# A change to a kernel

A Trainium2 kernel in Tile for eight cores. Each change is traced through the code before it is run; then its result is given, and at the end why.

## The inputs

From the reference program:

~~~python
D_MODEL = 1024
BATCH = 1
SEQ = 512
DEPTH = 2
CHUNK = 64
LEFT_CHUNKS = 8
BAND = (LEFT_CHUNKS + 1) * CHUNK
N_AB_LAYERS = (DEPTH + 1) // 2
N_C_LAYERS = DEPTH // 2
A_HEADS = 8
A_HEAD_DIM = 64
A_WIDTH = A_HEADS * A_HEAD_DIM
REL_CLIP = 128
B_HEADS = 8
B_HEAD_SIZE = 64
B_WIDTH = B_HEADS * B_HEAD_SIZE
W_LORA = 64
A_LORA = 64
G_LORA = 128
V_LORA = 32
DECAY_SCALE = 0.606531
GN_EPS = 64e-5
B_COLS = 3 * B_WIDTH + W_LORA + A_LORA + G_LORA
B_SPLITS = (B_WIDTH, 2 * B_WIDTH, 3 * B_WIDTH, 3 * B_WIDTH + W_LORA, 3 * B_WIDTH + W_LORA + A_LORA)
AB_IN_COLS = 3 * A_WIDTH + B_COLS
AB_MIX_WIDTH = A_WIDTH + B_WIDTH
D_RNN = 1280
C_BLOCKS = 10
C_BLOCK_W = D_RNN // C_BLOCKS
CONV_W = 4
RG_C = 8.0
D_FF = 2816
NORM_EPS = 1e-6
NEG_INF = -1e30
kernel_name = 'hybrid_chunked_attn_rwkv7_rglru_macaron'
_first_inputs = setup_float32
_narrow_inputs = setup_float32
~~~

The reference program's inputs, by name, type and shape, before any split over the cores:

~~~text
x: bfloat16 [1, 512, 1024]
norm_ffn: bfloat16 [2, 2, 1024]
ffn_w_gate: bfloat16 [2, 2, 1024, 2816]
ffn_w_up: bfloat16 [2, 2, 1024, 2816]
ffn_w_down: bfloat16 [2, 2, 2816, 1024]
norm_mix: bfloat16 [2, 1024]
ab_w_in: bfloat16 [1, 1024, 3328]
ab_w_out: bfloat16 [1, 1024, 1024]
att_rel_bias: bfloat16 [1, 8, 257]
rwkv_mu: bfloat16 [1, 1792]
rwkv_w0: bfloat16 [1, 512]
rwkv_w_up: bfloat16 [1, 64, 512]
rwkv_a0: bfloat16 [1, 512]
rwkv_a_up: bfloat16 [1, 64, 512]
rwkv_g_up: bfloat16 [1, 128, 512]
rwkv_k_k: bfloat16 [1, 512]
rwkv_k_a: bfloat16 [1, 512]
rwkv_r_k: bfloat16 [1, 8, 64]
rwkv_ln_w: bfloat16 [1, 512]
rwkv_ln_b: bfloat16 [1, 512]
rwkv_v0: bfloat16 [0, 512]
rwkv_v_down: bfloat16 [0, 512, 32]
rwkv_v_up: bfloat16 [0, 32, 512]
c_w_in: bfloat16 [1, 1024, 2560]
c_conv_w: bfloat16 [1, 4, 1280]
c_conv_b: bfloat16 [1, 1280]
c_wa: bfloat16 [1, 10, 128, 128]
c_ba: bfloat16 [1, 1280]
c_wx: bfloat16 [1, 10, 128, 128]
c_bx: bfloat16 [1, 1280]
c_lambda: bfloat16 [1, 1280]
c_w_out: bfloat16 [1, 1280, 1024]
norm_final: bfloat16 [1024]
~~~

## The kernel

This version passes the check below.

~~~python
import math
import concourse.bass as bass
from concourse import mybir
BF = mybir.dt.bfloat16
F32 = mybir.dt.float32
I32 = mybir.dt.int32
ALU = mybir.AluOpType
ACTF = mybir.ActivationFunctionType
AX = mybir.AxisListType
GROUPS = [list(range(8))]
CORES = ("core_a", "core_b", "hbm")
HT = 256
DECAY = 0.606531
MAGIC = 1597463007.0
NEG = -1e30
EPS_HI = 9.98377799987793e-07
GELU_C = 0.7978845608028654
def input_shard_spec():
    return {
        "ffn_w_gate": (None, None, None, CORES),
        "ffn_w_up": (None, None, None, CORES),
        "ffn_w_down": (None, None, CORES, None),
        "att_rel_bias": (None, CORES, None),
        "rwkv_w0": (None, CORES),
        "rwkv_w_up": (None, None, CORES),
        "rwkv_a0": (None, CORES),
        "rwkv_a_up": (None, None, CORES),
        "rwkv_g_up": (None, None, CORES),
        "rwkv_k_k": (None, CORES),
        "rwkv_k_a": (None, CORES),
        "rwkv_r_k": (None, CORES, None),
        "rwkv_ln_w": (None, CORES),
        "rwkv_ln_b": (None, CORES),
    }
def kernel(tc, ins, outs):
    nc = tc.nc
    V, S, P, PE, SP = nc.vector, nc.scalar, nc.gpsimd, nc.tensor, nc.sync
    out = outs[0]
    x = ins["x"]
    dbg = globals().get("DBG")
    from contextlib import ExitStack
    with ExitStack() as es:
        const = es.enter_context(tc.sbuf_pool(name="const", bufs=1))
        wts = es.enter_context(tc.sbuf_pool(name="wts", bufs=1))
        act = es.enter_context(tc.sbuf_pool(name="act", bufs=1))
        ps = es.enter_context(tc.psum_pool(name="ps", bufs=2))
        dram = es.enter_context(tc.tile_pool(name="dram", bufs=1, space=bass.MemoryType.DRAM))
        nps = [0]
        def bank(tag, shape, dt=F32):
            nps[0] += 1
            return ps.tile(shape, dt, tag=tag, name=f"ps{nps[0]}")
        pid = SP.partition_id()
        pidv = V.partition_id()
        wg, wu, wd = {}, {}, {}
        def load_ffn(f):
            l, i = divmod(f, 2)
            g = wts.tile([128, 8, 352], BF, tag="wg", name=f"wg{f}", bufs=3)
            u = wts.tile([128, 8, 352], BF, tag="wu", name=f"wu{f}", bufs=3)
            d = wts.tile([128, 3, 1024], BF, tag="wd", name=f"wd{f}", bufs=3)
            SP.dma_start(out=g[:], in_=ins["ffn_w_gate"][l, i].rearrange("(k p) c -> p k c", p=128))
            SP.dma_start(out=u[:], in_=ins["ffn_w_up"][l, i].rearrange("(k p) c -> p k c", p=128))
            SP.dma_start(out=d[:, 0:2, :], in_=ins["ffn_w_down"][l, i, 0:256].rearrange("(k p) c -> p k c", p=128))
            SP.dma_start(out=d[0:96, 2, :], in_=ins["ffn_w_down"][l, i, 256:352])
            wg[f], wu[f], wd[f] = g, u, d
        own = const.tile([64, 1024], BF, name="own")
        SP.dma_start(out=own[0:32, :], in_=x[0, bass.ds(pid * 32, 32), :])
        SP.dma_start(out=own[32:64, :], in_=x[0, bass.ds(pid * 32 + HT, 32), :])
        nrow = const.tile([56, 128], BF, name="nrow")
        S.dma_start(out=nrow[0:32, :], in_=ins["norm_ffn"].rearrange("a b (k p) -> (a b k) p", p=128))
        S.dma_start(out=nrow[32:48, :], in_=ins["norm_mix"].rearrange("a (k p) -> (a k) p", p=128))
        S.dma_start(out=nrow[48:56, :], in_=ins["norm_final"].rearrange("(k p) -> k p", p=128))
        load_ffn(0)
        prA = const.tile([16, 128], BF, name="prA")
        P.memset(prA[:], 0.0)
        prC = const.tile([16, 128], BF, name="prC")
        P.memset(prC[:], 0.0)
        h64 = pid * 64
        mu = ins["rwkv_mu"]
        def prow(r, c, n, src, rows=1):
            t, r = (prA, r) if r < 11 else (prC, r - 11)
            SP.dma_start(out=t[r:r + rows, c:c + n], in_=src)
        prow(0, 64, 64, mu[0:1, bass.ds(h64 + 1024, 64)])
        prow(1, 0, 64, mu[0:1, bass.ds(h64 + 512, 64)])
        prow(1, 64, 64, mu[0:1, bass.ds(h64, 64)])
        prow(2, 0, 128, mu[0, 1536:1792].rearrange("(a b) -> a b", a=2), 2)
        prow(4, 0, 64, ins["rwkv_w0"][:])
        prow(5, 0, 64, ins["rwkv_a0"][:])
        prow(6, 0, 64, ins["rwkv_k_k"][:])
        prow(7, 0, 64, ins["rwkv_k_a"][:])
        prow(8, 0, 64, ins["rwkv_r_k"][0])
        prow(9, 64, 64, ins["rwkv_ln_w"][:])
        prow(10, 64, 64, ins["rwkv_ln_b"][:])
        hrel = dram.tile([640], BF, name="hrel")
        rel = ins["att_rel_bias"]
        SP.dma_start(out=hrel[0:256], in_=rel[0, 0, 1:257])
        SP.dma_start(out=hrel[256:640].unsqueeze(1), in_=rel[0, 0, 256:257].unsqueeze(0).to_broadcast([384, 1]))
        mixw = wts.tile([128, 8192], BF, tag="mixw", name="mixw")
        wab = mixw[:, 0:5120].rearrange("p (k c) -> p k c", k=8)
        abin = ins["ab_w_in"]
        for n, base in ((0, 2048), (1, 1536), (4, 1024), (5, 2560), (8, 0), (9, 512)):
            SP.dma_start(
                out=wab[:, :, n * 64:(n + 1) * 64],
                in_=abin[0, :, bass.ds(h64 + base, 64)].rearrange("(k p) c -> p k c", p=128),
            )
        SP.dma_start(out=wab[:, :, 128:256], in_=abin[0, :, 3072:3200].rearrange("(k p) c -> p k c", p=128))
        SP.dma_start(out=wab[:, :, 384:512], in_=abin[0, :, 3200:3328].rearrange("(k p) c -> p k c", p=128))
        wz = wts.tile([128, 2, 64], BF, name="wz")
        P.memset(wz[:], 0.0)
        SP.dma_start(out=wz[0:64, 0, :], in_=ins["rwkv_w_up"][0])
        SP.dma_start(out=wz[64:128, 1, :], in_=ins["rwkv_a_up"][0])
        gup = wts.tile([128, 64], BF, name="gup")
        SP.dma_start(out=gup[:], in_=ins["rwkv_g_up"][0])
        wrev = const.tile([128, 512], BF, name="wrev")
        hap = hrel[0:128]
        SP.dma_start(out=wrev[:], in_=bass.AP(tensor=hap.tensor, offset=hap.offset, ap=[[1, 128], [1, 512]]))
        wo = mixw[:, 5120:6144]
        SP.dma_start(out=wo[0:64, :], in_=ins["ab_w_out"][0, bass.ds(h64, 64), :])
        SP.dma_start(out=wo[64:128, :], in_=ins["ab_w_out"][0, bass.ds(h64 + 512, 64), :])
        load_ffn(1)
        load_ffn(2)
        q4 = SP.snap(pid // 4)
        b2 = SP.snap(pid * 32 + 1024)
        b2f = SP.snap(q4 * 128 + 1024)
        b1 = SP.snap(pid * 128)
        prow(11, 0, 128, ins["c_conv_w"][0, :, bass.ds(b1, 128)], 4)
        prow(15, 0, 128, ins["c_conv_w"][0, :, bass.ds(b2f, 128)], 4)
        prow(19, 0, 128, ins["c_conv_b"][0:1, bass.ds(b1, 128)])
        prow(20, 0, 128, ins["c_conv_b"][0:1, bass.ds(b2f, 128)])
        prow(21, 0, 128, ins["c_ba"][0:1, bass.ds(b1, 128)])
        prow(22, 0, 128, ins["c_bx"][0:1, bass.ds(b1, 128)])
        prow(23, 0, 128, ins["c_lambda"][0:1, bass.ds(b1, 128)])
        prow(24, 0, 32, ins["c_ba"][0:1, bass.ds(b2, 32)])
        prow(24, 32, 32, ins["c_bx"][0:1, bass.ds(b2, 32)])
        prow(25, 0, 32, ins["c_lambda"][0:1, bass.ds(b2, 32)])
        wc = wts.tile([128, 8, 416], BF, name="wc")
        cin = ins["c_w_in"]
        def wcol(c, n, off):
            SP.dma_start(out=wc[:, :, c:c + n], in_=cin[0, :, bass.ds(off, n)].rearrange("(k p) c -> p k c", p=128))
        wcol(0, 128, pid * 128 + 1280)
        wcol(128, 128, q4 * 128 + 2304)
        wcol(256, 128, b1)
        wcol(384, 32, b2)
        wax = wts.tile([128, 2, 128], BF, name="wax")
        SP.dma_start(out=wax[:, 0, :], in_=ins["c_wa"][0, bass.ds(pid, 1)].rearrange("a c d -> (a c) d"))
        SP.dma_start(out=wax[:, 1, :], in_=ins["c_wx"][0, bass.ds(pid, 1)].rearrange("a c d -> (a c) d"))
        wax2f = wts.tile([128, 2, 128], BF, name="wax2f")
        SP.dma_start(out=wax2f[:, 0, :], in_=ins["c_wa"][0, bass.ds(q4 + 8, 1)].rearrange("a c d -> (a c) d"))
        SP.dma_start(out=wax2f[:, 1, :], in_=ins["c_wx"][0, bass.ds(q4 + 8, 1)].rearrange("a c d -> (a c) d"))
        wco = wts.tile([128, 2, 1024], BF, name="wco")
        SP.dma_start(out=wco[:, 0, :], in_=ins["c_w_out"][0, bass.ds(b1, 128), :])
        SP.dma_start(out=wco[0:32, 1, :], in_=ins["c_w_out"][0, bass.ds(b2, 32), :])
        load_ffn(3)
        ident = const.tile([128, 128], BF, name="ident")
        P.memset(ident[:], 1.0)
        P.affine_select(out=ident[:], in_=ident[:], compare_op=ALU.is_equal, fill=0.0, base=0,
                        pattern=[[-1, 128]], channel_multiplier=1)
        onesn = const.tile([128, 128], BF, name="onesn")
        V.memset(onesn[:], 1.0 / 1024)
        epsr = const.tile([1, 64], BF, name="epsr")
        V.memset(epsr[:, 0:32], EPS_HI)
        V.memset(epsr[:, 32:64], 1e-6 - EPS_HI)
        ones1 = const.tile([128, 128], BF, name="ones1")
        V.memset(ones1[:], 1.0)
        onesm = const.tile([128, 64], BF, name="onesm")
        V.memset(onesm[:], 1.0 / 64)
        gT = const.tile([128, 7, 8], F32, name="gT")
        pA = const.tile([128, 16], F32, name="pA")
        pC = const.tile([128, 16], F32, name="pC")
        omu = const.tile([128, 4], F32, name="omu")
        hb = const.tile([128, 8], F32, name="hb")
        biasc = const.tile([128, 4], F32, name="biasc")
        V.memset(biasc[:, 0:1], math.log(0.5))
        msk = const.tile([128, 5, 128], BF, name="msk")
        cmask = const.tile([128, 2, 64], BF, name="cmask")
        rst = const.tile([64, 4, 64], BF, name="rst")
        wb = const.tile([128, 512], BF, name="wb")
        lam = const.tile([128, 4, 2], F32, name="lam")
        cc = const.tile([128, 2, 2], F32, name="cc")
        sel = const.tile([128, 32], BF, name="sel")
        wax2 = wts.tile([128, 2, 32], BF, name="wax2")
        xr = [const.tile([128, 256], F32, name=f"xr{h}") for h in range(2)]
        def pc(r, lo=0, hi=128):
            return pA[lo:hi, r:r + 1] if r < 11 else pC[lo:hi, r - 11:r - 10]
        def setup_ab():
            for n, (val, strict, cm) in enumerate(((-1.0, True, 1), (-1.0, True, -1), (1.0, False, -1), (1.0, True, -1), (1.0, False, -1))):
                P.memset(msk[:, n, :], val)
                P.affine_select(out=msk[:, n, :], in_=msk[:, n, :], compare_op=ALU.is_gt if strict else ALU.is_ge,
                                fill=0.0, base=0, pattern=[[-cm, 128]], channel_multiplier=cm)
                if cm == 1:
                    P.memset(msk[64:128, n, 0:64], 0.0)
                else:
                    P.memset(msk[0:64, n, 64:128], 0.0)
            P.memset(cmask[:], 0.0)
            P.memset(cmask[0:64, 0, :], 1.0)
            P.memset(cmask[64:128, 1, :], 1.0)
            P.memset(rst[:], 1.0)
            P.memset(rst[:, :, 0:1], 0.0)
            P.memset(wrev[0:64, 0:64], NEG)
            V.tensor_copy(wb[:], wrev[:, ::-1])
            pp = bank("dn", [128, 16], BF)
            PE.transpose(pp[:], prA[:], ident[0:16, 0:16])
            V.tensor_copy(pA[:], pp[:])
            V.tensor_scalar(omu[:], pA[:, 0:4], -1.0, 1.0, ALU.mult, ALU.add)
            V.tensor_scalar_mul(hb[:, 0:2], pA[:, 4:6], 0.5)
            V.tensor_scalar_mul(hb[:, 5:6], pA[:, 7:8], 0.5)
            V.tensor_scalar(hb[:, 6:7], pA[:, 7:8], -0.5, 1.0, ALU.mult, ALU.add)
        def setup_c():
            pp = bank("dn", [128, 16], BF)
            PE.transpose(pp[:], prC[:], ident[0:16, 0:16])
            V.tensor_copy(pC[:], pp[:])
            V.tensor_scalar_mul(hb[:, 2:4], pC[:, 10:12], 0.5)
            V.tensor_scalar_mul(hb[:, 4:5], pC[:, 13:14], 0.5)
            for n, r in enumerate((12, 14)):
                V.tensor_copy(lam[:, 0, n:n + 1], pC[:, r:r + 1])
            S.activation(lam[:, 1, :], lam[:, 0, :], ACTF.Abs)
            S.activation(lam[:, 1, :], lam[:, 1, :], ACTF.Exp, scale=-1.0)
            S.activation(lam[:, 1, :], lam[:, 1, :], ACTF.Ln, bias=1.0)
            V.tensor_scalar(lam[:, 2, :], lam[:, 0, :], -1.0, 0.0, ALU.mult, ALU.max)
            V.tensor_add(lam[:, 1, :], lam[:, 1, :], lam[:, 2, :])
            V.tensor_scalar_mul(cc[:, 0, :], lam[:, 1, :], -8.0)
            V.tensor_scalar_mul(cc[:, 1, :], lam[:, 1, :], -4.0)
            q4v = V.snap((pidv % 4) * 32)
            V.tensor_copy(sel[:], ident[:, bass.ds(q4v, 32)])
            V.tensor_copy(wax2[:], wax2f[:, :, bass.ds(q4v, 32)])
        def rsqrt(y, m, t, q):
            V.tensor_scalar(y.bitcast(I32), m.bitcast(I32), -0.5, MAGIC, ALU.mult, ALU.add)
            V.tensor_mul(t, m, y)
            V.tensor_mul(t, t, y)
            V.tensor_scalar(q, t, 0.375, -1.25, ALU.mult, ALU.add)
            V.tensor_mul(q, q, t)
            V.scalar_tensor_tensor(y, q, 1.875, y, ALU.add, ALU.mult)
        def exchange(dst, src, stream, **pat):
            with tc.collective(replica_groups=GROUPS, shared_outs=[dst], sems=1, stream=stream) as c:
                (recv,) = c.sems
                inc = c.remote_dma_broadcast_einops(dst, src, remote_sem=recv, **pat)
                c.wait_inc(recv, inc, acquire=[dst], expected_ns=2200)
        def gather(h, src):
            dst = act.tile([128, 8, 256], BF, name=f"xn_{h}", bufs=2)
            exchange(dst[:], src[:], f"ag{h}", repeat="R p f -> S p R f")
            return dst
        def reduce_piece(h, p, snd, f):
            rv = act.tile([128, 8, 128], BF, name=f"rv_{h}{p}")
            exchange(rv[:], snd[:].rearrange("p s k t -> p s (k t)"), f"rs{h}{p}", rearrange="R p S f -> S p R f")
            t1 = act.tile([128, 4, 128], BF, name=f"ra_{h}")
            V.tensor_add(t1[:], rv[:, 0:4, :], rv[:, 4:8, :])
            t2 = act.tile([128, 2, 128], BF, name=f"rb_{h}")
            V.tensor_add(t2[:], t1[:, 0:2, :], t1[:, 2:4, :])
            t3 = act.tile([128, 128], F32, name=f"rc_{h}")
            V.tensor_add(t3[:], t2[:, 0, :], t2[:, 1, :])
            xs = xr[h][:, p * 128:(p + 1) * 128]
            V.scalar_tensor_tensor(xs, t3[:], f, xs, ALU.mult, ALU.add)
        def square(h, sq, xg, p, gi):
            c = slice(p * 128, (p + 1) * 128)
            S.activation(sq[:, c], xr[h][:, c], ACTF.Square)
            V.tensor_mul(xg[:, 4 * p:4 * p + 4, :], xr[h][:, c].rearrange("p (k t) -> p k t", k=4),
                         gT[:, gi, 4 * p:4 * p + 4].unsqueeze(2).to_broadcast([128, 4, 32]))
        def normed(h, sq, xg):
            mp = bank("dn", [128, 32])
            PE.matmul(mp[:], ones1[0:1, :], epsr[:, 0:32], start=True, stop=False)
            PE.matmul(mp[:], ones1[0:1, :], epsr[:, 32:64], start=False, stop=False)
            for k in range(8):
                PE.matmul(mp[:], onesn[:], sq[:, k * 32:(k + 1) * 32], start=False, stop=(k == 7))
            y = act.tile([128, 32], F32, name=f"rstd_{h}")
            ta = act.tile([128, 32], F32, name=f"rta_{h}")
            tb = act.tile([128, 32], F32, name=f"rtb_{h}")
            rsqrt(y[:], mp[:], ta[:], tb[:])
            xn = act.tile([128, 256], BF, name=f"xns_{h}")
            V.tensor_mul(xn[:].rearrange("p (k t) -> p k t", k=8), xg[:],
                         y[:].unsqueeze(1).to_broadcast([128, 8, 32]))
            return xn
        def normalise(h, gi):
            sq = act.tile([128, 256], BF, name=f"sq_{h}")
            xg = act.tile([128, 8, 32], F32, name=f"xg_{h}")
            return sq, xg
        def project_out(h, parts, f, gi, cost):
            sq, xg = normalise(h, gi)
            for p in range(2):
                snd = act.tile([128, 8, 4, 32], BF, name=f"snd_{h}{p}")
                for k2 in range(2):
                    o = bank("dn", [128, 2, 256])
                    for q in range(2):
                        ko = 4 * p + 2 * k2 + q
                        for n, (w, r) in enumerate(parts):
                            PE.matmul(o[:, q, :], w(ko), r, start=(n == 0), stop=(n == len(parts) - 1))
                    S.copy(snd[:, :, 2 * k2:2 * k2 + 2, :].rearrange("p s k t -> p k s t"),
                           o[:].rearrange("p k (s t) -> p k s t", s=8))
                reduce_piece(h, p, snd, f)
                square(h, sq, xg, p, gi)
                yield cost / 2, (0.0 if p == 0 else 4.6)
            xn = normed(h, sq, xg)
            yield 0.4, 0.0
            return xn
        def rhs_of(xnv, k):
            return xnv[:].rearrange("p r (k t) -> p r k t", k=8)[:, :, k, :]
        MT = (128, 128, 96)
        def ffn(f, h, xnv, gi):
            hT = act.tile([128, 3, 256], BF, name=f"hT_{h}")
            for m in range(3):
                w = MT[m]
                gu = bank("gu", [128, 2, 256])
                for i, wm in enumerate((wg[f], wu[f])):
                    for k in range(8):
                        PE.matmul(gu[0:w, i, :], wm[:, k, m * 128:m * 128 + w], rhs_of(xnv, k), start=(k == 0), stop=(k == 7))
                th = act.tile([128, 256], F32, name=f"sth_{h}", bufs=2)
                S.activation(th[0:w], gu[0:w, 0, :], ACTF.Tanh, scale=0.5)
                s = act.tile([128, 256], F32, name=f"sil_{h}", bufs=2)
                V.scalar_tensor_tensor(s[0:w], th[0:w], 1.0, gu[0:w, 0, :], ALU.add, ALU.mult)
                V.tensor_mul(hT[0:w, m, :], s[0:w], gu[0:w, 1, :])
                yield 2.1, (0.0 if m < 2 else 1.2)
            return (yield from project_out(h, [
                (lambda ko, m=m: wd[f][0:MT[m], m, ko * 128:(ko + 1) * 128], hT[0:MT[m], m, :]) for m in range(3)],
                0.25, gi, 3.2))
        raw = const.tile([128, 4, 513], BF, name="raw")
        V.memset(raw[:, :, 0:1], 0.0)
        kTa = const.tile([64, 512], BF, name="kTa")
        vnat = const.tile([128, 4, 128], BF, name="vnat")
        st0 = const.tile([64, 64], BF, name="st0")
        V.memset(st0[:], 0.0)
        state = [st0]
        MU = (1, 2, 0, 3)
        def proj(xnv, w, o, c, n):
            for k in range(8):
                PE.matmul(o, w[:, k, c:c + n], rhs_of(xnv, k), start=(k == 0), stop=(k == 7))
        def mixer_ab(h, xnv, gi):
            t0 = h * HT
            hi = slice(64, 128)
            sh = []
            for i in range(2):
                o = bank("gu", [128, 2, 256])
                for q in range(2):
                    proj(xnv, wab, o[:, q, :], (2 * i + q) * 128, 128)
                S.copy(raw[:, 2 * i:2 * i + 2, 1 + t0:1 + t0 + HT], o[:])
                for q in range(2):
                    n = 2 * i + q
                    m = MU[n]
                    prev = raw[:, n, t0:t0 + HT]
                    sc = act.tile([128, 256], BF, name=f"sc{n}")
                    S.mul(sc[:], o[:, q, :], omu[:, m:m + 1])
                    if n == 0:
                        kS = act.tile([64, 256], BF, name="kS")
                        V.scalar_tensor_tensor(kS[:], prev[0:64], pc(m, 0, 64), sc[0:64], ALU.mult, ALU.add)
                        rS = act.tile([64, 256], BF, name="rS")
                        V.scalar_tensor_tensor(rS[:], prev[64:128], pc(m, 64, 128), sc[64:128], ALU.mult, ALU.add)
                        sh.append(None)
                    else:
                        s = act.tile([128, 256], BF, name=f"sh{n}", bufs=2)
                        V.scalar_tensor_tensor(s[:], prev, pc(m), sc[:], ALU.mult, ALU.add)
                        sh.append(s)
                if i == 0:
                    S.activation(sh[1][0:64], sh[1][0:64], ACTF.Tanh)
                    sqk = act.tile([64, 256], BF, name="sqk")
                    S.activation(sqk[:], kS[:], ACTF.Square, scale=pc(6, 0, 64))
                yield 2.1, 0.0
            _, l4, v2, gd = sh
            zp = bank("dn", [64, 2, 256])
            PE.matmul(zp[:, 0, :], wz[:, 0, :], l4[:])
            PE.matmul(zp[:, 1, :], wz[:, 1, :], l4[:])
            thw = act.tile([64, 256], F32, name="thw")
            S.activation(thw[:], zp[:, 0, :], ACTF.Tanh, bias=hb[0:64, 0:1], scale=0.5)
            tha = act.tile([64, 256], F32, name="tha")
            S.activation(tha[:], zp[:, 1, :], ACTF.Tanh, bias=hb[0:64, 1:2], scale=0.5)
            ss = bank("dn", [64, 256])
            PE.matmul(ss[:], ones1[0:64, 0:64], sqk[:])
            lw = act.tile([64, 256], F32, name="lw")
            V.tensor_scalar(lw[:], thw[:], -0.5 * DECAY, -0.5 * DECAY, ALU.mult, ALU.add)
            L = act.tile([64, 256], F32, name="L")
            V.tensor_tensor_scan(L[:], rst[:].rearrange("p a b -> p (a b)"), lw[:], 0.0, ALU.mult, ALU.add)
            G = act.tile([64, 4, 65], F32, name="G", bufs=2)
            V.memset(G[:, :, 0:1], 1.0)
            S.activation(G[:, :, 1:65], L[:].rearrange("p (c t) -> p c t", c=4), ACTF.Exp)
            gi_ = act.tile([64, 256], F32, name="gi")
            S.activation(gi_[:], L[:], ACTF.Exp, scale=-1.0, bias=biasc[0:64, 0:1])
            ssm = act.tile([64, 256], F32, name="ssm")
            V.tensor_scalar_max(ssm[:], ss[:], 1e-24)
            yield 0.5, 0.0
            o = bank("gu", [128, 256])
            proj(xnv, wab, o[:], 512, 128)
            qT = act.tile([64, 256], BF, name="qT")
            S.mul(qT[:], o[0:64], 0.125)
            S.copy(kTa[:, t0:t0 + HT], o[64:128])
            tp = bank("gu", [128, 2, 128], BF)
            for j in range(2):
                PE.transpose(tp[:, j, :], v2[:, j * 128:(j + 1) * 128], ident[:])
            S.copy(vnat[:, 2 * h:2 * h + 2, :], tp[:])
            S.activation(gd[:], gd[:], ACTF.Tanh, scale=0.5)
            V.tensor_scalar(gd[:], gd[:], 0.5, 0.5, ALU.mult, ALU.add)
            yield 1.2, 3.0
            rn = act.tile([64, 256], F32, name="rn")
            rt = act.tile([64, 2, 256], F32, name="rt")
            rsqrt(rn[:], ssm[:], rt[:, 0, :], rt[:, 1, :])
            kk = act.tile([64, 256], F32, name="kk")
            V.scalar_tensor_tensor(kk[:], kS[:], pc(6, 0, 64), rn[:], ALU.mult, ALU.mult)
            m1 = act.tile([64, 256], F32, name="m1")
            V.tensor_scalar(m1[:], tha[:], hb[0:64, 5:6], hb[0:64, 6:7], ALU.mult, ALU.add)
            kp = act.tile([64, 256], F32, name="kp")
            V.tensor_mul(kp[:], kS[:], m1[:])
            ab = act.tile([64, 2, 256], BF, name="ab", bufs=2)
            c4 = "p (c t) -> p c t"
            V.tensor_mul(ab[:, 0, :].rearrange(c4, c=4), kk[:].rearrange(c4, c=4), G[:, :, 0:64])
            V.tensor_mul(ab[:, 1, :].rearrange(c4, c=4), rS[:].rearrange(c4, c=4), G[:, :, 1:65])
            bk = act.tile([64, 2, 256], BF, name="bk", bufs=2)
            V.scalar_tensor_tensor(kk[:], tha[:], 1.0, kk[:], ALU.add, ALU.mult)
            V.tensor_mul(bk[:, 0, :], kk[:], gi_[:])
            V.scalar_tensor_tensor(bk[:, 1, :], kp[:], 2.0, gi_[:], ALU.mult, ALU.mult)
            rk = act.tile([64, 256], BF, name="rk")
            V.scalar_tensor_tensor(rk[:], rS[:], pc(8, 0, 64), kp[:], ALU.mult, ALU.mult)
            oT = act.tile([128, 256], BF, name="oT", bufs=2)
            bon = act.tile([128, 256], F32, name="bon", bufs=2)
            def attention(j):
                jt = 2 * h + j
                nk = 128 * (jt + 1)
                sp_ = bank("gu", [128, 512])
                PE.matmul(sp_[:, 0:nk], qT[:, j * 128:(j + 1) * 128], kTa[:, 0:nk], start=True, stop=False)
                PE.matmul(sp_[:, 0:nk], ident[:], wb[:, 384 - 128 * jt:512], start=False, stop=True)
                nm = act.tile([128, 1], F32, name=f"nm{j}")
                V.tensor_reduce(nm[:], sp_[:, 0:nk], AX.X, ALU.max, negate=True)
                pe_ = act.tile([128, 512], BF, name=f"pexp{j}")
                sm = act.tile([128, 1], F32, name=f"sm{j}")
                S.activation(pe_[:, 0:nk], sp_[:, 0:nk], ACTF.Exp, bias=nm[:], accum_out=sm[:])
                ri = act.tile([128, 1], F32, name=f"ri{j}")
                V.reciprocal(ri[:], sm[:])
                V.tensor_scalar_mul(pe_[:, 0:nk], pe_[:, 0:nk], ri[:])
                yield 0.4, 0
                tp = bank("gu", [128, 4, 128], BF)
                for kt in range(jt + 1):
                    PE.transpose(tp[:, kt, :], pe_[:, kt * 128:(kt + 1) * 128], ident[:])
                pt = act.tile([128, 4, 128], BF, name=f"pt{j}")
                S.copy(pt[:, 0:jt + 1, :], tp[:, 0:jt + 1, :])
                yield 0.3, 0
                op = bank("gu", [64, 128])
                for kt in range(jt + 1):
                    PE.matmul(op[:], vnat[:, kt, 0:64], pt[:, kt, :], start=(kt == 0), stop=(kt == jt))
                S.copy(oT[0:64, j * 128:(j + 1) * 128], op[:])
                yield 0.3, 0
            cores = {}
            def core(j):
                tag = f"c{j}"
                sl = slice(j * 128, (j + 1) * 128)
                vn = vnat[:, 2 * h + j, 64:128]
                e = bank(tag, [128, 3, 128])
                PE.matmul(e[:, 0, :], ab[:, 0, sl], bk[:, 0, sl])
                PE.matmul(e[:, 1:3, :], bk[:, 0, sl], ab[:, :, sl])
                E_ = act.tile([128, 3, 128], BF, name=f"E{j}")
                V.tensor_mul(E_[:], e[:], msk[:, 0:3, :])
                a = bank(tag, [128, 2, 128])
                PE.matmul(a[:], bk[:, 1, sl], ab[:, :, sl])
                A_ = act.tile([128, 2, 128], BF, name=f"A{j}")
                V.tensor_mul(A_[:], a[:], msk[:, 3:5, :])
                X = act.tile([128, 128], BF, name=f"X{j}", bufs=2)
                V.tensor_add(X[:], E_[:, 1, :], ident[:])
                yield 0.4, 0
                Y = act.tile([128, 2, 64], BF, name=f"Y{j}")
                b2_ = act.tile([128, 2, 2, 64], BF, name=f"b2{j}")
                D = E_
                for lv in range(5):
                    d2 = bank(tag, [128, 2, 128])
                    PE.matmul(d2[:, 0, :], D[:, 1, :], D[:, 0, :])
                    if lv < 4:
                        PE.matmul(d2[:, 1, :], D[:, 0, :], D[:, 1, :])
                    Dn = act.tile([128, 2, 128], BF, name=f"D{j}", bufs=2)
                    w = 2 if lv < 4 else 1
                    S.copy(Dn[:, 0:w, :], d2[:, 0:w, :])
                    yield 0.15, 0
                    if lv == 1:
                        tn = bank(tag, [128, 3, 64], BF)
                        PE.transpose(tn[:, 0, :], ab[:, 0, sl], ident[0:64, 0:64])
                        PE.transpose(tn[:, 1, :], bk[:, 0, sl], ident[0:64, 0:64])
                        PE.transpose(tn[:, 2, :], bk[:, 1, sl], ident[0:64, 0:64])
                        V.tensor_mul(b2_[:], tn[:, 1:3, :].unsqueeze(2).to_broadcast([128, 2, 2, 64]),
                                     cmask[:].unsqueeze(1).to_broadcast([128, 2, 2, 64]))
                        S.copy(Y[:, 0, :], tn[:, 0, :])
                    if lv == 2:
                        yp = bank(tag, [128, 64])
                        PE.matmul(yp[:], A_[:, 0, :], vn)
                        V.tensor_copy(Y[:, 1, :], yp[:])
                    xp = bank(tag, [128, 128])
                    PE.matmul(xp[:], Dn[:, 0, :], X[:])
                    Xn = act.tile([128, 128], BF, name=f"X{j}", bufs=2)
                    V.tensor_add(Xn[:], xp[:], X[:])
                    X, D = Xn, Dn
                    yield 0.15, 0
                hp = bank(tag, [128, 128])
                PE.matmul(hp[:], X[:], Y[:].rearrange("p a b -> p (a b)"))
                HB = act.tile([128, 128], BF, name=f"HB{j}")
                V.tensor_scalar_mul(HB[:], hp[:], -1.0)
                yield 0.1, 0
                rm = bank(tag, [64, 256])
                PE.matmul(rm[:, 0:128], HB[:, 0:64], E_[:, 2, :])
                PE.matmul(rm[:, 128:256], HB[:, 0:64], b2_[:, 0, :, :])
                rho = act.tile([64, 128], BF, name=f"rho{j}")
                V.tensor_add(rho[:], rm[:, 0:128], ab[:, 1, sl])
                M = act.tile([64, 2, 64], BF, name=f"M{j}")
                V.tensor_add(M[:], rm[:, 128:256].rearrange("p (a b) -> p a b", a=2),
                             ident[0:64, 0:64].unsqueeze(1).to_broadcast([64, 2, 64]))
                yield 0.2, 0
                cores[j] = (vn, HB, E_, A_, b2_, rho, M)
            gens = [core(0), core(1), attention(0), attention(1)]
            bp = bank("dn", [128, 256])
            PE.matmul(bp[64:128], ones1[0:64, 0:64], rk[:])
            V.tensor_mul(bon[64:128], bp[64:128], v2[64:128])
            S.activation(bon[64:128], bon[64:128], ACTF.Identity, bias=pc(10, 64, 128))
            yield 0.1, 2.0
            while done["core"] < h:
                yield 0.0, 0.5
            while gens:
                tot = 0
                for g in list(gens):
                    try:
                        tot += next(g)[0]
                    except StopIteration:
                        gens.remove(g)
                yield tot, 0.7
            done["core"] = h + 1
            while done["ab"] < h:
                yield 0.0, 0.5
            oS = act.tile([128, 256], BF, name="oS")
            for j in range(2):
                vn, HB, E_, A_, b2_, rho, M = cores[j]
                oc = bank("c0", [128, 128])
                PE.matmul(oc[hi], HB[:, 64:128], E_[:, 2, :], start=True, stop=False, skip_group_check=True)
                PE.matmul(oc[hi], vn, A_[:, 1, :], start=False, stop=False, skip_group_check=True)
                for c in range(2):
                    sp2 = bank("c1", [64, 64])
                    PE.matmul(sp2[:], b2_[:, 1, c, :], vn, start=True, stop=False)
                    PE.matmul(sp2[:], b2_[:, 0, c, :], HB[:, 64:128], start=False, stop=False)
                    PE.matmul(sp2[:], M[:, c, :], state[0][:], start=False, stop=True)
                    PE.matmul(oc[64:128, c * 64:(c + 1) * 64], state[0][:], rho[:, c * 64:(c + 1) * 64],
                              start=False, stop=(c == 1), skip_group_check=True)
                    sn = act.tile([64, 64], BF, name="state", bufs=2)
                    V.tensor_scalar_mul(sn[:], sp2[:], G[:, 2 * j + c, 64:65])
                    state[0] = sn
                    yield 0.2, 0.4
                S.copy(oS[hi, j * 128:(j + 1) * 128], oc[hi])
            done["ab"] = h + 1
            mn = bank("c0", [128, 256])
            PE.matmul(mn[hi], onesm[hi, :], oS[hi])
            ocn = act.tile([128, 256], BF, name="ocn")
            V.tensor_sub(ocn[hi], oS[hi], mn[hi])
            osq = act.tile([128, 256], BF, name="osq")
            S.activation(osq[hi], ocn[hi], ACTF.Square)
            yield 0.15, 1.0
            vr = bank("c0", [128, 256])
            PE.matmul(vr[hi], onesm[hi, :], osq[hi])
            gps = bank("c1", [128, 256])
            PE.matmul(gps[hi], gup[:], gd[:])
            lv_ = act.tile([128, 256], F32, name="lvar")
            V.tensor_scalar_add(lv_[hi], vr[hi], 64e-5)
            on = act.tile([128, 256], F32, name="on")
            gt = act.tile([128, 2, 256], F32, name="gt")
            rsqrt(on[hi], lv_[hi], gt[hi, 0, :], gt[hi, 1, :])
            V.tensor_mul(on[hi], ocn[hi], on[hi])
            V.scalar_tensor_tensor(on[hi], on[hi], pc(9, 64, 128), bon[hi], ALU.mult, ALU.add)
            V.tensor_mul(oT[hi], on[hi], gps[hi])
            yield 0.3, 3.5
            return (yield from project_out(h, [(lambda ko: wo[:, ko * 128:(ko + 1) * 128], oT[:])], 1.0, gi, 1.1))
        xb = const.tile([128, 2, 515], BF, name="xb")
        V.memset(xb[:, :, 0:3], 0.0)
        hs = [const.tile([128, 512], F32, name="hs1"), const.tile([32, 512], F32, name="hs2")]
        def mixer_c(h, xnv, gi):
            t0 = h * HT
            o = bank("c0", [128, 2, 256])
            xc = []
            for n in range(2):
                proj(xnv, wc, o[:, n, :], n * 128, 128)
                S.copy(xb[:, n, 3 + t0:3 + t0 + HT], o[:, n, :])
                cv = act.tile([128, 256], F32, tag=("lw", "L")[n], name=f"cv{n}")
                wr = 11 + 4 * n
                V.tensor_scalar(cv[:], xb[:, n, t0 + 3:t0 + 3 + HT], pc(wr + 3), pc(19 + n), ALU.mult, ALU.add)
                for j in range(2):
                    V.scalar_tensor_tensor(cv[:], xb[:, n, t0 + j:t0 + j + HT], pc(wr + j), cv[:], ALU.mult, ALU.add)
                xcb = act.tile([128, 256], BF, name=f"xc{n}")
                V.scalar_tensor_tensor(xcb[:], xb[:, n, t0 + 2:t0 + 2 + HT], pc(wr + 2), cv[:], ALU.mult, ALU.add)
                xc.append(xcb)
                yield 1.05, 0.0
            gate = bank("c1", [128, 2, 256])
            ge = []
            for n, (c, w) in enumerate(((256, 128), (384, 32))):
                proj(xnv, wc, gate[0:w, n, :], c, w)
                yield 1.05, 0.0
            ga = bank("c0", [128, 2, 256])
            PE.matmul(ga[:, 0, :], wax[:, 0, :], xc[0][:])
            PE.matmul(ga[:, 1, :], wax[:, 1, :], xc[0][:])
            gb = bank("c1", [64, 2, 256])
            PE.matmul(gb[:, 0, :], wax2[:].rearrange("p a b -> p (a b)"), xc[1][:])
            PE.matmul(gb[0:32, 1, :], sel[:], xc[1][:])
            thr = act.tile([128, 256], F32, tag="ssm", name="thr")
            S.activation(thr[:], ga[:, 0, :], ACTF.Tanh, scale=0.5, bias=hb[:, 2:3])
            th2 = act.tile([64, 256], F32, tag="kk", name="th2")
            S.activation(th2[:], gb[:, 0, :], ACTF.Tanh, scale=0.5, bias=hb[0:64, 4:5])
            thi = act.tile([128, 256], F32, tag="rn", name="thi")
            S.activation(thi[:], ga[:, 1, :], ACTF.Tanh, scale=0.5, bias=hb[:, 3:4])
            thi2 = act.tile([32, 256], F32, tag="m1", name="thi2")
            S.copy(thi2[:], th2[32:64])
            for n, w in ((0, 128), (1, 32)):
                g = gate[0:w, n, :]
                s = act.tile([128, 256], F32, tag=("thw", "tha")[n], name=f"gs{n}")
                S.activation(s[0:w], g, ACTF.Square)
                V.tensor_scalar(s[0:w], s[0:w], 0.044715, 1.0, ALU.mult, ALU.add)
                V.tensor_mul(s[0:w], s[0:w], g)
                S.activation(s[0:w], s[0:w], ACTF.Tanh, scale=GELU_C)
                V.scalar_tensor_tensor(s[0:w], s[0:w], 1.0, g, ALU.add, ALU.mult)
                ge.append(s)
            yield 0.6, 0.0
            while done["c"] < h:
                yield 0.0, 0.5
            outs_ = []
            for n, (p, tr, ti, xs, gl) in enumerate(((128, thr, thi, xc[0][:], ge[0]), (32, th2, thi2, gb[0:32, 1, :], ge[1]))):
                a = act.tile([128, 256], F32, tag=("kp", "bon")[n], name=f"a{n}", bufs=(1, 2)[n])
                S.activation(a[0:p], tr[0:p], ACTF.Exp, scale=cc[0:p, 1, n:n + 1], bias=cc[0:p, 1, n:n + 1])
                a2 = act.tile([128, 256], F32, tag=("gi", "lvar")[n], name=f"a2{n}")
                S.activation(a2[0:p], tr[0:p], ACTF.Exp, scale=cc[0:p, 0, n:n + 1], bias=cc[0:p, 0, n:n + 1])
                V.tensor_scalar(a2[0:p], a2[0:p], -1.0, 1.0, ALU.mult, ALU.add)
                V.tensor_scalar_max(a2[0:p], a2[0:p], 0.0)
                y = act.tile([128, 256], F32, tag=("on", "G")[n], name=f"sy{n}", bufs=(1, 2)[n])
                st = act.tile([128, 2, 256], F32, tag=("gt", "rt")[n], name=f"st{n}")
                rsqrt(y[0:p], a2[0:p], st[0:p, 0, :], st[0:p, 1, :])
                V.tensor_mul(y[0:p], y[0:p], a2[0:p])
                b = act.tile([128, 256], F32, tag=("cb0", "cb1")[n], name=f"b{n}")
                V.scalar_tensor_tensor(b[0:p], ti[0:p], 1.0, xs, ALU.add, ALU.mult)
                V.scalar_tensor_tensor(b[0:p], b[0:p], 0.25, y[0:p], ALU.mult, ALU.mult)
                hh = hs[n]
                V.tensor_tensor_scan(hh[0:p, t0:t0 + HT], a[0:p], b[0:p],
                                     0.0 if h == 0 else hh[0:p, t0 - 1:t0], ALU.mult, ALU.add)
                yo = act.tile([128, 256], BF, name=f"y{n}")
                V.tensor_mul(yo[0:p], hh[0:p, t0:t0 + HT], gl[0:p])
                outs_.append(yo)
            done["c"] = h + 1
            yield 0.0, 8.0
            return (yield from project_out(h, [
                (lambda ko: wco[:, 0, ko * 128:(ko + 1) * 128], outs_[0][:]),
                (lambda ko: wco[0:32, 1, ko * 128:(ko + 1) * 128], outs_[1][0:32])], 1.0, gi, 2.1))
        done = {"ab": 0, "c": 0, "core": 0}
        def first(h):
            if h == 0:
                ot = bank("gu", [128, 8, 64], BF)
                for k in range(8):
                    PE.transpose(ot[:, k, :], own[:, k * 128:(k + 1) * 128], ident[0:64, 0:64])
                for i in range(2):
                    V.tensor_copy(xr[i][:].rearrange("p (k t) -> p k t", k=8), ot[:, :, i * 32:(i + 1) * 32])
                gp = bank("gu", [128, 64], BF)
                PE.transpose(gp[:, 0:56], nrow[:], ident[0:56, 0:56])
                V.tensor_copy(gT[:].rearrange("p a b -> p (a b)"), gp[:, 0:56])
            sq, xg = normalise(h, 0)
            for p in range(2):
                square(h, sq, xg, p, 0)
            xn = normed(h, sq, xg)
            yield 0.5, 0.0
            return xn
        def net(h):
            xn = yield from first(h)
            for stage, gi in ((0, 4), ("ab", 1), (1, 2), (2, 5), ("c", 3), (3, 6)):
                cur = gather(h, xn)
                yield 0.0, 4.0
                if stage == "ab":
                    if h == 0:
                        setup_ab()
                    xn = yield from mixer_ab(h, cur, gi)
                elif stage == "c":
                    if h == 0:
                        setup_c()
                    xn = yield from mixer_c(h, cur, gi)
                else:
                    xn = yield from ffn(stage, h, cur, gi)
            tp = bank("dn", [32, 8, 128], BF)
            for k in range(8):
                PE.transpose(tp[:, k, :], xn[:, k * 32:(k + 1) * 32], ident[:])
            fo = act.tile([32, 1024], BF, name="fo")
            V.tensor_copy(fo[:], tp[:].rearrange("p k f -> p (k f)"))
            fa = wts.tile([128, 8, 1024], BF, tag="mixw", name="fa")[0:32]
            exchange(fa[:], fo[:], f"ag{h}", repeat="R p f -> S p R f")
            SP.dma_start(out=out[0, h * HT:(h + 1) * HT, :].rearrange("(r p) f -> p r f", p=32), in_=fa[:])
        threads = [net(0), net(1)]
        ready = [0.0, 0.1]
        now = 0.0
        while threads:
            i = min(range(len(threads)), key=lambda n: ready[n])
            try:
                pe, lat = next(threads[i])
            except StopIteration:
                del threads[i], ready[i]
                continue
            now = max(now, ready[i]) + pe
            ready[i] = now + lat
~~~

## The check

Each version is built for the chip and then run in the instruction-level simulator with its race detector on. The run must end, and the outputs must be finite and agree with the reference within bounds. A version can fail by a data race, a semaphore race, a deadlock, NaN or inf, wrong values, a read of memory that it has not written, or a refusal by the build. The simulator fills memory that was never written with NaN and refuses most reads of bytes that still belong to an earlier tile. Tile gives a tile its slot at its first write; tiles of one tag take their slots in the order in which the code first writes them, while other ready work may be reordered; a deadlock over slots is found when the kernel is built. The race detector takes semaphore waits and drains, with what follows from them, as order. Queue order serves between TensorE's matmuls and transposes, except in the row-tile case below; on another engine it does not order a compute instruction's write after an earlier compute instruction's read, whatever the distance. It also counts as data races, when nothing orders them, two engines on one PSUM bank and 32-partition quadrant, reads included; two matmuls from different row tiles of one tiling mode into one bank and quadrant; and two Pool instructions in which different Q7 cores both read or both write the same 16 partitions, the cores being counted from each operand's start partition. A wait on an engine's compute instruction covers its earlier compute instructions. Most reads of SBUF or PSUM bytes last written under another tensor's name are refused, padding included.

## Change 1, to the kernel above

~~~diff
--- before.py
+++ after.py
@@ -238,9 +238,11 @@
             dst = act.tile([128, 8, 256], BF, name=f"xn_{h}", bufs=2)
             exchange(dst[:], src[:], f"ag{h}", repeat="R p f -> S p R f")
             return dst
-        def reduce_piece(h, p, snd, f):
+        def scatter_piece(h, p, snd):
             rv = act.tile([128, 8, 128], BF, name=f"rv_{h}{p}")
             exchange(rv[:], snd[:].rearrange("p s k t -> p s (k t)"), f"rs{h}{p}", rearrange="R p S f -> S p R f")
+            return rv
+        def reduce_piece(h, p, rv, f):
             t1 = act.tile([128, 4, 128], BF, name=f"ra_{h}")
             V.tensor_add(t1[:], rv[:, 0:4, :], rv[:, 4:8, :])
             t2 = act.tile([128, 2, 128], BF, name=f"rb_{h}")
@@ -274,6 +276,7 @@
             return sq, xg
         def project_out(h, parts, f, gi, cost):
             sq, xg = normalise(h, gi)
+            rvs = []
             for p in range(2):
                 snd = act.tile([128, 8, 4, 32], BF, name=f"snd_{h}{p}")
                 for k2 in range(2):
@@ -284,11 +287,14 @@
                             PE.matmul(o[:, q, :], w(ko), r, start=(n == 0), stop=(n == len(parts) - 1))
                     S.copy(snd[:, :, 2 * k2:2 * k2 + 2, :].rearrange("p s k t -> p k s t"),
                            o[:].rearrange("p k (s t) -> p k s t", s=8))
-                reduce_piece(h, p, snd, f)
+                rvs.append(scatter_piece(h, p, snd))
+                yield cost / 2, (0.0 if p == 0 else max(0.0, 2.9 - cost / 2))
+            for p in range(2):
+                reduce_piece(h, p, rvs[p], f)
                 square(h, sq, xg, p, gi)
-                yield cost / 2, (0.0 if p == 0 else 4.6)
+                yield 0.0, (min(1.6, cost / 2) if p == 0 else 1.5)
             xn = normed(h, sq, xg)
-            yield 0.4, 0.0
+            yield 0.4, 1.7
             return xn
         def rhs_of(xnv, k):
             return xnv[:].rearrange("p r (k t) -> p r k t", k=8)[:, :, k, :]
@@ -361,6 +367,7 @@
             S.activation(tha[:], zp[:, 1, :], ACTF.Tanh, bias=hb[0:64, 1:2], scale=0.5)
             ss = bank("dn", [64, 256])
             PE.matmul(ss[:], ones1[0:64, 0:64], sqk[:])
+            yield 0.4, 0.9
             lw = act.tile([64, 256], F32, name="lw")
             V.tensor_scalar(lw[:], thw[:], -0.5 * DECAY, -0.5 * DECAY, ALU.mult, ALU.add)
             L = act.tile([64, 256], F32, name="L")
@@ -372,7 +379,7 @@
             S.activation(gi_[:], L[:], ACTF.Exp, scale=-1.0, bias=biasc[0:64, 0:1])
             ssm = act.tile([64, 256], F32, name="ssm")
             V.tensor_scalar_max(ssm[:], ss[:], 1e-24)
-            yield 0.5, 0.0
+            yield 0.0, 0.0
             o = bank("gu", [128, 256])
             proj(xnv, wab, o[:], 512, 128)
             qT = act.tile([64, 256], BF, name="qT")
@@ -384,12 +391,13 @@
             S.copy(vnat[:, 2 * h:2 * h + 2, :], tp[:])
             S.activation(gd[:], gd[:], ACTF.Tanh, scale=0.5)
             V.tensor_scalar(gd[:], gd[:], 0.5, 0.5, ALU.mult, ALU.add)
-            yield 1.2, 3.0
+            yield 1.2, 0.0
             rn = act.tile([64, 256], F32, name="rn")
             rt = act.tile([64, 2, 256], F32, name="rt")
             rsqrt(rn[:], ssm[:], rt[:, 0, :], rt[:, 1, :])
             kk = act.tile([64, 256], F32, name="kk")
             V.scalar_tensor_tensor(kk[:], kS[:], pc(6, 0, 64), rn[:], ALU.mult, ALU.mult)
+            yield 0.0, 2.0
             m1 = act.tile([64, 256], F32, name="m1")
             V.tensor_scalar(m1[:], tha[:], hb[0:64, 5:6], hb[0:64, 6:7], ALU.mult, ALU.add)
             kp = act.tile([64, 256], F32, name="kp")
@@ -398,6 +406,7 @@
             c4 = "p (c t) -> p c t"
             V.tensor_mul(ab[:, 0, :].rearrange(c4, c=4), kk[:].rearrange(c4, c=4), G[:, :, 0:64])
             V.tensor_mul(ab[:, 1, :].rearrange(c4, c=4), rS[:].rearrange(c4, c=4), G[:, :, 1:65])
+            yield 0.0, 1.4
             bk = act.tile([64, 2, 256], BF, name="bk", bufs=2)
             V.scalar_tensor_tensor(kk[:], tha[:], 1.0, kk[:], ALU.add, ALU.mult)
             V.tensor_mul(bk[:, 0, :], kk[:], gi_[:])
@@ -499,7 +508,7 @@
             PE.matmul(bp[64:128], ones1[0:64, 0:64], rk[:])
             V.tensor_mul(bon[64:128], bp[64:128], v2[64:128])
             S.activation(bon[64:128], bon[64:128], ACTF.Identity, bias=pc(10, 64, 128))
-            yield 0.1, 2.0
+            yield 0.1, 1.5
             while done["core"] < h:
                 yield 0.0, 0.5
             while gens:
@@ -644,13 +653,13 @@
             for p in range(2):
                 square(h, sq, xg, p, 0)
             xn = normed(h, sq, xg)
-            yield 0.5, 0.0
+            yield 0.5, 1.7
             return xn
         def net(h):
             xn = yield from first(h)
             for stage, gi in ((0, 4), ("ab", 1), (1, 2), (2, 5), ("c", 3), (3, 6)):
                 cur = gather(h, xn)
-                yield 0.0, 4.0
+                yield 0.0, 2.4
                 if stage == "ab":
                     if h == 0:
                         setup_ab()
@@ -669,15 +678,18 @@
             fa = wts.tile([128, 8, 1024], BF, tag="mixw", name="fa")[0:32]
             exchange(fa[:], fo[:], f"ag{h}", repeat="R p f -> S p R f")
             SP.dma_start(out=out[0, h * HT:(h + 1) * HT, :].rearrange("(r p) f -> p r f", p=32), in_=fa[:])
-        threads = [net(0), net(1)]
-        ready = [0.0, 0.1]
+        threads = {0: net(0), 1: net(1)}
+        ready = {0: 0.0, 1: 0.1}
         now = 0.0
-        while threads:
-            i = min(range(len(threads)), key=lambda n: ready[n])
-            try:
-                pe, lat = next(threads[i])
-            except StopIteration:
-                del threads[i], ready[i]
-                continue
-            now = max(now, ready[i]) + pe
-            ready[i] = now + lat
+        with tc.manual_schedule(engines={mybir.EngineType.PE, mybir.EngineType.Activation, mybir.EngineType.DVE}):
+            while threads:
+                first_ready = max(now, min(ready.values()))
+                i = min(n for n in threads if ready[n] <= first_ready)
+                now = max(now, ready[i])
+                try:
+                    pe, lat = next(threads[i])
+                except StopIteration:
+                    del threads[i], ready[i]
+                    continue
+                now += pe
+                ready[i] = now + lat
~~~

### Trace

1. The hunks, in order.
   - `reduce_piece` splits into `scatter_piece` (tile `rv_{h}{p}`, stream `rs{h}{p}`) and an arithmetic half that takes `rv`.
   - `project_out` sends both pieces, then reduces both, with new yields.
   - `mixer_ab` gets a yield after the `ss` matmul (a "dn" bank is held across it), one after `kk`, one after `ab`, and altered costs.
   - `first` and `net` change latencies.
   - The driver becomes dictionaries, prefers thread 0 among ready ones, and runs under `tc.manual_schedule` for PE, Activation and DVE.

2. Split reduction. `rv_{h}0` and `rv_{h}1` are separate names, so both can be live. `rvs[p]` is written by `exchange` in the first loop and read by `V.tensor_add(t1[:], rv[:, 0:4, :], ...)` in the second. `square` for both p precedes `normed`, so `sq` and `xg` are fully written. Values are unchanged.

3. What does the manual schedule mean? The named engines are taken to keep traced order; the definition is not printed. A slot is then dangerous when a tile's first write is traced before the last read of the tile whose slot it needs, and that read lies behind the blocked engine. The order in which the driver calls `next` therefore decides.

4. "dn" banks, two slots. `ss` stays live over `yield 0.4, 0.9`. The other thread may trace `o` of `project_out` or `mp` of `normed`; each is read in the same segment, so it needs one slot at a time. Can both threads hold `ss` at once? The run in step 5 has thread 0 read its `ss` at 33.2 and thread 1 write its own near 45.6. "dn" closes.

5. The driver by hand (time, r0, r1).
   - Thread 0 `first`: now 0.5, r0 2.2. Thread 1: now 1.0, r1 2.7. Gathers: r0 4.6, r1 5.1.
   - Thread 0 runs three FFN tiles to 10.9 (r0 12.1); thread 1 one tile to 13.0. Thread 0 sends two pieces to 16.2 (r0 17.5).
   - Thread 1 tile to 18.3; thread 0 reduces (r0 19.9); thread 1 tile to 20.4 (r1 21.6); thread 0 reduces (r0 21.9); thread 1 piece to 23.2; thread 0 `normed` to 23.6 (r0 25.3); thread 1 piece to 25.2 (r1 26.5).
   - Thread 0 gathers for "ab" at 25.3, enters `mixer_ab` at 27.7, reaches the `ss` yield at 32.3 and the `kk` yield at 34.4 (r0 36.4). Thread 1 meanwhile reduces and normalises (r1 36.5).
   - Thread 0 traces `ab` at 36.4, `bk`, `rk` and `bp` at 37.8 (now 37.9, r0 39.4). Thread 1 gathers at 36.5, r1 38.9.

6. Single-slot front tiles: does thread 1 write `kS`, `rS`, `thw`, `kk` or `rk` too early? Its first `mixer_ab` segment is at 38.9. Thread 0's last reads are in `lw` (33.2), in `kp` (36.4), and in `bk`, `rk` and `bp` (37.8). All are traced earlier. `sh{n}`, `G`, `ab`, `bk`, `oT` and `bon` have `bufs=2`. These close.

7. The cores. Thread 0's `while gens` takes 13 yielding rounds, since `core` yields 1 + 10 + 1 + 1 times, then a round in which both cores end.
   - Round 1 goes from 41.0 to 42.6, round 2 ends at 45.6, round 3 at 47.2, round 4 at 48.7, then about one round per 1.0.
   - Thread 1's `zp` segment ends at 46.0; its `proj` at 48.4; `kk` sets r1 50.7; `ab` sets r1 52.1; `bp` at 52.1 sets r1 53.7.
   - At 53.7 thread 0 is only done with round 9, so thread 1 enters `while done["core"] < h: yield 0.0, 0.5` and polls.

8. Thread 0 leaves the rounds at some time t near 59. In one segment it sets `done["core"] = h + 1`, passes `done["ab"] < 0`, and traces j=0, c=0: `oc` in "c0", `sp2` in "c1", `sn`. It yields 0.2, 0.4, so now is t+0.2 and r0 is t+0.6. Thread 1's last poll was no later than t, so r1 is at most t+0.5. Then `first_ready` is at most t+0.5, below r0, and thread 1 is picked. It sees `done["core"]` = 1 and traces its first round before thread 0's j=0, c=1 and before j=1.

9. Do the core tiles have room for that? `E_ = act.tile([128, 3, 128], BF, name=f"E{j}")` has no `bufs`, and `act` has `bufs=1`. `A{j}`, `b2{j}`, `HB{j}`, `rho{j}` and `M{j}` are alike.
   - For j=0, E0 of thread 0 was last read by `PE.matmul(oc[hi], HB[:, 64:128], E_[:, 2, :], ...)`, already traced. That closes.
   - For j=1, the same matmul on E1 is two thread-0 segments away. Thread 1's `V.tensor_mul(E_[:], e[:], msk[:, 0:3, :])` for E1 needs the slot of thread 0's E1. DVE stops there until PE performs the j=1 `oc` matmul.

10. Can PE get there with DVE stopped?
   - Thread 1's core(1) traced `e` and `a`, both tag "c1". Thread 0's first `sp2` is read by its `sn`, earlier on DVE, so both slots become free and `e` and `a` take them.
   - Their readers are the blocked E1 multiply and the A1 multiply behind it.
   - Next for thread 0 is j=0, c=1: `sp2 = bank("c1", [64, 64])`. No "c1" slot is free, so its PE write waits for DVE. The j=1 `oc` matmul lies behind it on PE.
   - DVE waits for PE, PE for DVE: a cycle.

11. Did the earlier driver trace a similar overlap? Possibly, but there other ready work could be reordered, so thread 0's j=1 reads could run first. The fixed order removes that freedom. That explains a passing start but closes nothing here.

12. Remaining places. "gu" tiles are all read in the segment that writes them. In `mixer_c`, `gate` and then `gb` each hold a "c1" slot across yields, but thread 0's lat there is 0.0, so it continues at once up to the 8.0 yield. No new operand, memory or engine appears, so legality and values are untouched.

13. Weighing. The split reduction and the `ss` yield hold. The fault met is the E1 slot: thread 1's first write is ordered on DVE before thread 0's last PE read, and "c1" banks close the circle. It follows from the static trace order. The doubt is how strictly the unseen schedule context pins order. The forecast is a slot deadlock, found while building.

Verdict before the run: it deadlocks (chance of passing: 17 in 100).

### Result

The version deadlocked.

~~~text
concourse.bass_interp.DeadlockException: Deadlock detected!
Tile E1_1145 (needed by I-1146, InstTensorTensor from kernel.py::453) is waiting for a slot of tag 'E1' (without tag= or offset=, a tile's tag is its name) of pool 'act' (bufs=1); all of that tag's slots are held by E1_849.
Tile ps82_1175 (needed by I-1176, InstMatmult from kernel.py::533) is waiting for a slot of tag 'c1' of pool 'ps' (bufs=2); all of that tag's slots are held by ps78_1142, ps79_1147.
If the tiles on a line above must be live at the same time, raise bufs= for their tag or give some of them another tag.
Core 0, ins I-1150, InstTensorTensor from kernel.py::457 deadlocked waiting for instruction I-1146, InstTensorTensor from kernel.py::453 to start in instruction I-1150
Core 0, ins I-1152, InstTensorTensor from kernel.py::459 deadlocked waiting for instruction I-1146, InstTensorTensor from kernel.py::453 to complete in instruction I-1152
Core 0, ins I-1152, InstTensorTensor from kernel.py::459 deadlocked waiting for instruction I-1150, InstTensorTensor from kernel.py::457 to start in instruction I-1152
Core 0, ins I-1157, InstTensorReduce from kernel.py::425 deadlocked waiting for instruction I-1152, InstTensorTensor from kernel.py::459 to start in instruction I-1157
Core 0, ins I-1160, InstActivation from kernel.py::428 deadlocked waiting for instruction I-1157, InstTensorReduce from kernel.py::425 to complete in instruction I-1160
Core 0, ins I-1162, InstReciprocal from kernel.py::430 deadlocked waiting for instruction I-1160, InstActivation from kernel.py::428 to complete in instruction I-1162
Core 0, ins I-1162, InstReciprocal from kernel.py::430 deadlocked waiting for instruction I-1157, InstTensorReduce from kernel.py::425 to start in instruction I-1162
Core 0, ins I-1163, InstTensorScalarPtr from kernel.py::431 deadlocked waiting for instruction I-1160, InstActivation from kernel.py::428 to complete in instruction I-1163
[cut]
~~~

## Trying a fix

Steps 8 to 10 found this: E1_1145, needed by I-1146, waits for E1_849, while ps82_1175 waits behind ps78_1142 and ps79_1147 in "c1". The second half's rounds must follow the first half's last core-tile reads; moving the printed gate supplies that without extra memory.

~~~diff
--- before.py
+++ after.py
@@ -520,5 +520,4 @@
                         gens.remove(g)
                 yield tot, 0.7
-            done["core"] = h + 1
             while done["ab"] < h:
                 yield 0.0, 0.5
@@ -541,4 +540,5 @@
                     yield 0.2, 0.4
                 S.copy(oS[hi, j * 128:(j + 1) * 128], oc[hi])
+            done["core"] = h + 1
             done["ab"] = h + 1
             mn = bank("c0", [128, 256])
~~~

Thread 1 now polls until both j passes are traced, so every read of E, A, b2, HB, rho and M precedes its rewrite. Polling ends because thread 0 never waits on thread 1. No space is added. In mixer_c, y0 and y1 keep one slot across the 8.0 yield, but project_out needs only PE and Activation there, so no circle is seen. The register snap in setup_c under the fixed schedule and unseen timing remain the risks. Chance of passing: 82 in 100.

The patched version passed the check.

The run confirms that with the flag set after the j loop the build finds no slot cycle and the check ends clean; nothing was run on a chip. The cause's "must follow" holds only with one slot per tag, and only where the last read cannot be reached while the rewriting engine is blocked; a second slot was not run. The patch cures the fault and gives up the overlap of thread 1's rounds with thread 0's state loop. No run tested either hunk alone, and `V.snap` in `setup_c` gave no trouble.

## Why change 1 failed

The code decides this: under a fixed engine order, a single-slot tile whose rewrite is traced before its last read blocks the rewriting engine until that read is done, so the read must be reachable without that engine. `act` has `bufs=1`, and E1 keeps a read in the j=1 pass, behind the flag. PE reaches that read only past `sp2`, which needs a "c1" slot that the blocked DVE would have to free.

The same flag line stands in the passing kernel. There `tc.manual_schedule` was absent, so the j=1 `oc` matmul, which needs no state, could likely go before `sp2` (not run).

On a chip. The build stops while the instructions are being ordered, so no program exists and nothing reaches a chip.

The trace in hindsight. The forecast was right, with the right cause, and steps 8 to 10 decided it. Recounted from the code, the driver times of step 5, the 13 yields of step 7 and its round 9 at 53.7 hold, and t comes to 59.1.

Step 3 rested on a guess, that the unprinted `tc.manual_schedule` keeps traced order. The deadlock fits it, and so does the pass of the patched version, which keeps that context and changes only where the flag is set. Step 11, on why the older driver escaped, remains a likely account that no run isolates.

To carry over. When a change pins engine order over interleaved threads, check each single-slot tile that the other thread will rewrite: either its last read is traced before the hand-over flag is set, or that read can be reached while the rewriting engine is blocked. For the second case, follow which shared PSUM slots the other thread fills first.
